# A change to a kernel

A Trainium2 kernel in Tile. Each change is traced through the code before it is run; then its result is given, and at the end why.

## The inputs

From the reference program:

~~~python
D_MODEL = 1024
BATCH = 1
SEQ = 256
DEPTH = 1
CHUNK = 64
CONV_K = 4
GDN_HEADS = D_MODEL // 128
GDN_DK = 128
GDN_DV = 128
GDN_QK = GDN_HEADS * GDN_DK
GDN_V = GDN_HEADS * GDN_DV
GDN_CONV_CH = 2 * GDN_QK + GDN_V
SSD_P = 64
SSD_HEADS = D_MODEL // SSD_P
SSD_G = 2
SSD_N = 128
SSD_INNER = SSD_HEADS * SSD_P
SSD_BC = SSD_G * SSD_N
SSD_CONV_CH = SSD_INNER + 2 * SSD_BC
MIX_WIDTH = GDN_V + SSD_INNER
IN_WIDTH = GDN_CONV_CH + GDN_V + 2 * GDN_HEADS + SSD_INNER + SSD_CONV_CH + SSD_HEADS
N_EXPERTS = 32
TOP_K = 4
D_FF = D_MODEL
SWIGLU_ALPHA = 1.702
SWIGLU_LIMIT = 7.0
EXPERT_BLOCK = 128
EPS = 1e-6
_first_inputs = first_inputs
_narrow_inputs = first_inputs
NSA_HEADS = 8
NSA_KV_GROUPS = 2
NSA_HEADS_PER_GROUP = NSA_HEADS // NSA_KV_GROUPS
NSA_HEAD_DIM = 64
CMP_BLOCK = 32
CMP_STRIDE = 16
CMP_RATIO = CMP_BLOCK // CMP_STRIDE
CMP_HIDDEN = 256
SLC_BLOCK = 64
SLC_TOPK = 16
WINDOW = 512
Q_BLOCK = 128
GLA_HEADS = 4
GLA_KEY_DIM = 64
GLA_VAL_DIM = 128
GLA_RANK = 16
def setup_inputs(seed=0):
    out = dict(first_inputs(seed))
    for name, value in second_inputs(seed + 1).items():
        if name != "x":
            out[name + "_2"] = value
    return out
def setup_inputs(seed=0):
    import zlib
    import numpy as np
    out = dict(_drawn_inputs(seed))
    spreads = {}
    factors = {'ssd_d': 8.0,
     'g_mix_2': 8.0,
     'cmp_pos_k_2': 38.218,
     'cmp_w1_k_2': 4.803,
     'cmp_b1_k_2': 64.0,
     'cmp_w2_k_2': 4.559,
     'cmp_b2_k_2': 64.0,
     'cmp_pos_v_2': 33.275,
     'cmp_b1_v_2': 33.64,
     'cmp_b2_v_2': 33.611,
     'gla_b_a_2': 8.0,
     'gla_norm_g_2': 8.0,
     'g_ffn_2': 5.455,
     'b_grp_2': 64.0,
     'b_exp_2': 24.296,
     'g_final_2': 8.287}
    for name, (base, spread) in spreads.items():
        noise = np.random.default_rng([zlib.crc32(name.encode()), seed]).standard_normal(out[name].shape)
        drawn = base * np.exp(spread * noise) if base else spread * noise
        out[name] = jnp.asarray(drawn.astype(out[name].dtype))
    for name, factor in factors.items():
        out[name] = (out[name] * factor).astype(out[name].dtype)
    return out
~~~

## The kernel

This version passes the check below. Parts that the changes do not touch are left out, as marked.

~~~python
import math
from contextlib import ExitStack
from collections import deque
import numpy as np
import concourse.bass as bass
import concourse.tile as tile
from concourse import mybir
from concourse.bass import ds
from concourse._compat import with_exitstack
F32 = mybir.dt.float32
F32R = mybir.dt.float32r
I32 = mybir.dt.int32
# ... lines 13 to 17 left out
P = 128
T = 256
D = 1024
KD = 8
# ... lines 22 to 32 left out
    same = (row // 64) == (col // 64)
# ... lines 34 to 96 left out
class Stream:
    def __init__(self, nc):
        self.nc = nc
        self.todo, self.live, self.free = deque(), deque(), deque()
        self.held = deque()
# ... lines 102 to 107 left out
    def close(self, pool):
        self.free = deque(f for f in self.free if f[0] is not pool)
        self.out[pool] = sum(f[0] is pool for f in [c[1] for c in self.live] + list(self.held))
# ... lines 111 to 113 left out
        if slot[0] in self.out:
# ... lines 115 to 120 left out
    def add(self, phase, src, shape, parts=None, split=False):
        self.todo.append((phase, src, shape, parts, split))
    def fill(self):
        while self.todo and len(self.live) < self.cap:
            phase, src, shape, parts, split = self.todo[0]
            slot = next((f for f in self.free if phase in f[1]), None)
            if slot is None:
# ... lines 128 to 137 left out
            for i, ps in parts or [(slice(None), src)]:
# ... lines 139 to 148 left out
    def ready(self):
# ... lines 150 to 152 left out
        for i, (v, slot, sp) in enumerate(self.live):
# ... lines 154 to 157 left out
    def _split(self):
        t = self._next(True)
        if t is None:
# ... lines 161 to 185 left out
def run_all(*gens):
    for _ in turns(*gens):
        pass
def turns(*gens):
    gens = list(gens)
    while gens:
        for g in list(gens):
            if next(g, gens) is gens:
# ... lines 194 to 198 left out
def weave(main, *sides):
    due = [0.0] * len(sides)
    for _ in main:
        for i, (g, rate) in enumerate(sides):
            due[i] += rate
            while due[i] >= 1:
                due[i] -= 1
                next(g, None)
def kernel_body(ctx, tc, ins, consts, out):
# ... lines 208 to 213 left out
    ws = Stream(nc)
    def mm(o, l, r, start=True, stop=True):
        return nc.tensor.matmul(o, l, r, start=start, stop=stop)
    def warm(n, ins, src):
        with tc.issue_after(ins.ins):
            pt = bank()
            for _ in range(n):
                mm(pt, C("ident"), src)
    def tt(o, a, b, op=ALU.mult, eng=None):
        (eng or nc.vector).tensor_tensor(o, a, b, op=op)
    def act(o, i, f, **kw):
        nc.scalar.activation(o, i, f, **kw)
# ... lines 226 to 243 left out
    def vectors(st, rows, parts):
# ... lines 245 to 247 left out
        for n, cnt, src in parts:
            SP.dma_start(t[r:r + cnt], (ins[n][0:1] if src is None else src).rearrange("o (r q) -> (o r) q", q=P))
            offs[n] = (no + r, cnt)
            r += cnt
# ... lines 252 to 265 left out
    pA = Sides(tc, "pA", {"a4", "wh", "wl", "vT", "cf", "gb0", "gh", "ssx", "jkx", "ss", "rsv", "rsq", "rs"})
# ... lines 267 to 271 left out
    def split_into(src, hi, lo, eng=None, scale=None):
        if scale is None:
            act(hi, src, AF.Copy)
            tt(lo, src, hi.bitcast(F32), ALU.subtract, eng=eng)
        else:
            act(hi, src, AF.Copy, scale=scale)
            nc.vector.scalar_tensor_tensor(lo, src, scale, hi.bitcast(F32), op0=ALU.mult, op1=ALU.subtract)
    def splitter(pool):
        def f(w):
# ... lines 281 to 283 left out
            for i in range(NSPL):
                c = slice(i * n, (i + 1) * n)
                split_into(w[:, c], hi[:, c], lo[:, c], eng=None if i in k.spd else nc.gpsimd)
            return hi, lo
        return f
    ws.splitter = splitter(pA)
# ... lines 290 to 314 left out
    def row_rms(src, name, pool, jtag="a4", jbufs=None):
        ss = pool.tile([P, 2], F32, tag=name + "ss", name="ss")
        junk = pool.tile([P, D], F32, tag=jtag, bufs=jbufs or NA4, name="junk")
        for t in range(2):
            act(junk, src[:, t], AF.Square, accum_out=ss[:, t:t + 1])
        rs = pool.tile([P, 2], F32, tag=name + "rs", name="rs")
        rstd(rs, ss, 1.0 / D, pool, "rs")
        return rs
    def transpose_mod(dst, src, scale_col, shift_col):
        for kk in range(KD):
            pt = bank()
            for t in range(2):
                nc.tensor.transpose(pt[:, t * P:(t + 1) * P], src[t][:, kk * P:(kk + 1) * P], ident)
            if shift_col is not None:
# ... lines 329 to 339 left out
    def ada_first():
# ... lines 341 to 350 left out
        act(mr, pm, AF.Copy)
# ... lines 352 to 358 left out
    def ada_batch(b):
# ... lines 360 to 364 left out
        for kk in range(KD):
            while not ws.ready():
                yield
            w = ws.get()
            if acc is None:
# ... lines 370 to 386 left out
    for _ in range(NAD):
        next(a0)
# ... lines 389 to 393 left out
    for k2 in range(4):
# ... lines 395 to 398 left out
        act(h32[k2 // 2][:, (k2 % 2) * 2:(k2 % 2) * 2 + 2].rearrange("p a b -> p (a b)"), pt, AF.Copy)
    run_all(a0)
# ... lines 401 to 419 left out
    for n, cnt in (("gdn_a_log", 8), ("ssd_a_log", 16), ("gdn_dt_bias", 8), ("ssd_dt_bias", 16), ("ssd_d", 16)):
        SP.dma_start(rowsA[:, o:o + cnt], ins[n][0:1, :].to_broadcast([P, cnt]))
        ro[n] = rowsA[:, o:o + cnt]
        o += cnt
# ... lines 424 to 426 left out
    for kk in range(KD):
        h = h32[kk // 4][:, kk % 4]
        nc.vector.tensor_scalar(h, h, a1[:, kk:kk + 1], mcol[:, kk:kk + 1], op0=ALU.mult, op1=ALU.add)
        split_into(h, hT[0][:, kk], hT[1][:, kk], eng=nc.gpsimd if kk % 2 else None)
# ... lines 431 to 447 left out
    pB_cm = tc.tile_pool(name="pB", bufs=1, reuse_waits="tile")
    pB = pB_cm.__enter__()
    ps_cm = tc.tile_pool(name="psB", bufs=1, space=PSUM, reuse_waits="tile")
# ... lines 451 to 471 left out
def mixer1(k):
    nc, tc, ws, pA = k.nc, k.tc, k.ws, k.pA
    mm, mm3, tt, act, bank, C, ident = k.mm, k.mm3, k.tt, k.act, k.bank, k.C, k.ident
# ... lines 475 to 520 left out
    tt(es[:, 1], cm[:, 64:96], cm[:, 16:48], ALU.subtract)
# ... lines 522 to 526 left out
    def conv_silu(pj, wc, ct, nct, dst, bias=None):
        y = pA.tile([P, T], F32, tag="cv_y", bufs=2, name="cv_y")
        w = lambda j: wc[:, j * nct + ct:j * nct + ct + 1]
        if bias is None:
            act(y, pj, AF.Copy, scale=w(3))
        else:
            act(y, pj, AF.Identity, scale=w(3), bias=bias)
# ... lines 534 to 588 left out
    def emit(c, pj):
        if c < 8:
            xT = pA.tile([P, T], F32, tag="vT", bufs=2, name="xT")
            conv_silu(pj, cws, c, 12, xT, bias=hb[:, c:c + 1])
            pt = bank()
            for t in range(2):
                nc.tensor.transpose(pt[:, t * P:(t + 1) * P], xT[:, t * P:(t + 1) * P], ident)
                act(xs[t][:, c * P:(c + 1) * P], pt[:, t * P:(t + 1) * P], AF.Copy)
        else:
            conv_silu(pj, cws, c, 12, bc[:, c - 8], bias=hb[:, c:c + 1])
    ada1 = k.ada_batch(1)
    weave(proj_ch(6, emit), (ada1, RA[0]))
    def ssd():
        xdt = [a4(f"xdt{t}") for t in range(2)]
        for t in range(2):
            tt(h3(xdt[t]), h3(xs[t]), dt[:, t, :, None].to_broadcast([P, 16, 64]))
            tt(h3(xs[t]), h3(xs[t]), ro["ssd_d"][:, :, None].to_broadcast([P, 16, 64]), eng=nc.gpsimd)
        xw = a4("xw")
        tt(h3(xw), h3(xdt[0]), es4[:, 1, 0, :, None].to_broadcast([P, 16, 64]), eng=nc.gpsimd)
        yield
        st = a4("st")
        for g in range(2):
# ... lines 611 to 616 left out
            act(st[:, g * 512:(g + 1) * 512], pS, AF.Copy)
# ... lines 618 to 625 left out
        act(e16, C("eye32")[:48, 0:16], AF.Copy)
# ... lines 627 to 630 left out
        act(hl, pt[:48, :T], AF.Copy)
        tt(hl[32:48], pt[32:48, :T], hl[32:48].bitcast(F32), ALU.subtract)
        for g in range(2):
            m = [a4("m") for _ in range(2)]
            for q in range(4):
                pg = bank()
                for i in range(2):
                    h = g * 8 + q * 2 + i
                    mm(pg[:, i * T:(i + 1) * T], e16[:, h:h + 1].to_broadcast([48, P]), hl)
                    for t in range(2):
                        c0 = (q * 2 + i) * P
                        V.scalar_tensor_tensor(m[t][:, c0:c0 + P], pg[:, i * T + t * P:i * T + t * P + P], acum[:, t, h:h + 1],
                                               C("negT"), op0=ALU.subtract, op1=ALU.add)
# ... lines 644 to 671 left out
    def emit_kq(a):
        def f(h, pj):
# ... lines 674 to 676 left out
            for t in range(2):
# ... lines 678 to 680 left out
                if a == 0:
                    act(kd[t][:, h * P:(h + 1) * P], pt[:, t * P:(t + 1) * P], AF.Copy)
# ... lines 683 to 685 left out
    run_all(ada1)
    ys = xs
# ... lines 688 to 697 left out
    def gdn_prep():
        ls = pA.tile([P, 2, 16], F32, name="ls")
        act(ls, ssq, AF.Ln, bias=C("eps"))
# ... lines 701 to 703 left out
        V.scalar_tensor_tensor(rB, ls[:, :, 0:8], -0.5, gam, op0=ALU.mult, op1=ALU.subtract)
# ... lines 705 to 747 left out
        for t in range(2):
            o3 = kd[t].rearrange("p (h d) -> p h d", h=8)
            tt(o3, o3, eK[:, t, :, None].to_broadcast([P, 8, P]), eng=nc.gpsimd)
# ... lines 751 to 772 left out
        for b in (2, 4, 8, 16):
# ... lines 774 to 779 left out
            for hf in range(2):
# ... lines 781 to 783 left out
                tt(Yc[:, H], Yc[:, H], p2[:, :T], ALU.subtract)
# ... lines 785 to 789 left out
        for r in range(4):
            c0 = (r % 2) * 32
            tt(v3(Y)[R4[r], :, c0:c0 + 32], v3(Yc, 32)[R4[r]], b32[R4[r]], eng=nc.gpsimd)
        p1 = bank()
        for c in range(2):
# ... lines 795 to 798 left out
            act(Qc[a], p1[a], AF.Copy)
# ... lines 800 to 812 left out
    def ssd_gate():
        def emit(g, t, pj):
            g2 = twice_silu(pj)
            y = ys[t][:, g * 512:(g + 1) * 512]
            tt(y, y, g2, eng=nc.gpsimd)
            jk = pA.tile([P, 512], F32, tag="t2b", bufs=2, name="jk2")
            act(jk, y, AF.Square, accum_out=ssy[:, t * 2 + g:t * 2 + g + 1])
        yield from proj_wide(2, lambda part, kk, t: hT[part][:, kk, t * P:(t + 1) * P], emit)
# ... lines 821 to 828 left out
    def ssd_cat():
        for c in range(8):
# ... lines 831 to 834 left out
            act(cf, pt[:, :T], AF.Copy, scale=colv("ssd_norm_g")[:, c:c + 1])
# ... lines 836 to 839 left out
    def out_part(i, t, pj):
# ... lines 841 to 843 left out
        tt(x[:, t, sl], x[:, t, sl], d, ALU.add, eng=nc.gpsimd)
    ssd_out = proj_wide(2, lambda part, kk, t: cats[kk // 4][part][:, kk % 4, t * P:(t + 1) * P], out_part)
    vt = []
    def emit_v(h, pj):
# ... lines 848 to 852 left out
        for t in range(2):
            nc.tensor.transpose(pt[:, t * P:(t + 1) * P], vT[:, t * P:(t + 1) * P], ident)
            act(vt[t][:, h * P:(h + 1) * P], pt[:, t * P:(t + 1) * P], AF.Copy)
# ... lines 856 to 858 left out
    run_all(fill)
    S = a4("S")
# ... lines 861 to 871 left out
    def gdn_steps():
        for n in range(4):
# ... lines 874 to 880 left out
            for hg in range(2):
# ... lines 882 to 890 left out
                for h in HG[hg]:
                    V.scalar_tensor_tensor(r[R, ms(h)], pk[R, ms(h)], eA[R, t, h:h + 1], vt[t][R, h * P:(h + 1) * P], op0=ALU.mult, op1=ALU.subtract)
                for h in HG[hg]:
                    act(oq[Rx, ms(h)], pq[Rx, ms(h)], AF.Copy, scale=eC[Rx, t, h:h + 1])
# ... lines 895 to 897 left out
            for hg in range(2):
# ... lines 899 to 902 left out
                act(vn[R], pv[R], AF.Copy, scale=1.0 if n == 0 else -1.0)
# ... lines 904 to 938 left out
    run_all(fill, ada2)
# ... lines 940 to 967 left out
    l = lambda part, kk, t: catg[kk // 4][part][:, kk % 4, t * P:(t + 1) * P]
    run_all(proj_wide(1, l, emit.wide))
    run_all(proj_tok(2, l, lambda i, pj: emit(i + 2, pj)))
# ... lines 971 to 996 left out
def moe1_chunks(ws, ins):
    gu, dn = ins["moe_w_gu"], ins["moe_w_down"]
    for p in range(17):
        if p < 16:
            for kk in range(KD):
                for e in (2 * p, 2 * p + 1):
                    ws.add("B", gu[0, e, kk * P:(kk + 1) * P, :], (2048,))
# ... lines 1004 to 1012 left out
def router_logits(k, pool, add, tile, rw, n):
# ... lines 1014 to 1026 left out
    def turn(i):
# ... lines 1028 to 1033 left out
        for j in range(2):
            xT = tile()
            if j:
                k.act(xT, pt[:, T:], AF.Copy)
# ... lines 1038 to 1044 left out
    def logits(dst, bias):
        lT = tile()
        k.act(lT[:n], pl[:n, :T], AF.Copy)
        ss = pool.tile([P, 2], F32, name="ss")
        nc.vector.tensor_reduce(ss, ssx, axis=AX.X, op=ALU.add)
        k.rstd(k.rs2, ss, 1.0 / D, pool, "rs")
# ... lines 1051 to 1053 left out
        for t in range(2):
            nc.vector.scalar_tensor_tensor(dst[:, t], pt[:, t * P:t * P + n], k.rs2[:, t:t + 1], bias, op0=ALU.mult, op1=ALU.add)
    return emit, logits
def slots_of(k, pool, sel, pos):
    pp = k.bank()
    k.mm(pp[:, 0:64], k.C("strict"), sel.rearrange("p t e -> p (t e)"), stop=False)
    i = k.mm(pp[:, 32:64], k.Cb("ones"), sel[:, 0], start=False)
# ... lines 1061 to 1063 left out
    k.nc.vector.tensor_scalar(off, sel, -1e4, 1e4, op0=ALU.mult, op1=ALU.add)
    k.tt(pos, off, pp[:, :64].rearrange("p (t e) -> p t e", t=2), ALU.add)
def rounds_of(k, pool, sel, S):
    V = k.nc.vector
    E = P // S
    ng = 32 // E
    pp = k.bank()
    k.mm(pp[:, 0:32], k.Cb("ones"), sel[:, 0], stop=False)
    k.mm(pp[:, 0:32], k.Cb("ones"), sel[:, 1], start=False)
    gm = pool.tile([1, 3 * ng], F32, name="gm")
    V.tensor_reduce(gm[:, 0:ng], pp[0:1, 0:32].rearrange("p (g e) -> p g e", e=E), axis=AX.X, op=ALU.max)
    V.memset(gm[:, ng:2 * ng], 0.0)
    for c in range(1, T // S):
        V.scalar_tensor_tensor(gm[:, ng:2 * ng], gm[:, 0:ng], float(S * c), gm[:, ng:2 * ng], op0=ALU.is_gt, op1=ALU.add)
    V.tensor_reduce(gm[:, 2 * ng:2 * ng + 1], gm[:, ng:2 * ng], axis=AX.X, op=ALU.max)
    V.tensor_scalar(gm[:, 2 * ng:2 * ng + 1], gm[:, 2 * ng:2 * ng + 1], 0.0, float(ng), op0=ALU.is_gt, op1=ALU.mult)
    extra = pool.tile([1, ng], I32, name="extra")
    V.tensor_copy(extra, gm[:, ng:2 * ng])
    any_ = pool.tile([1, 1], I32, name="any")
    V.tensor_copy(any_, gm[:, 2 * ng:2 * ng + 1])
    return any_, extra
def down_rows(f):
    return slice(f // 2 * 256 + f % 2, (f // 2 + 1) * 256, 2)
class Moe:
    def __init__(self, k, pool, perm, acol, scol, pos, Gw, gate, F, S):
        self.__dict__.update(locals())
        x = k.x
        self.xo = pool.tile([P, 2, D], F32, name="xo")
        if perm:
            tiles = lambda a: a.rearrange("q t (p d) -> q t d p", d=KD)
        else:
            tiles = lambda a: a.rearrange("q t (d p) -> q t d p", p=P)
# ... lines 1096 to 1102 stand in the diff
        self.bias = None
        self.tick = lambda: None
    def select(self, ne, pos, base=None):
        k, pool, nc, S = self.k, self.pool, self.k.nc, self.S
        sel = pool.tile([P, 2, 4, 64], F32, tag="sel", bufs=1, name="sel").rearrange("p t a b -> p t (a b)")[:, :, :ne * S]
        s4 = sel.rearrange("p t (e s) -> p t e s", s=S)
        sh = [P, 2, ne, S]
        io = self.iota[:, None, None, :].to_broadcast(sh)
        pb = pos[:, :, :, None].to_broadcast(sh)
        for t in range(2):
            if base is None:
                k.tt(s4[:, t], io[:, t], pb[:, t], ALU.is_equal)
            else:
                nc.vector.scalar_tensor_tensor(s4[:, t], io[:, t], base, pb[:, t], op0=ALU.add, op1=ALU.is_equal)
        return sel
    def weigh(self, ne, sel, Gw):
        k, pool, nc, S = self.k, self.pool, self.k.nc, self.S
        s4 = sel.rearrange("p t (e s) -> p t e s", s=S)
        sg = pool.tile([P, 2, 4, 64], F32, tag="g1", bufs=2, name="sg").rearrange("p t a b -> p t (a b)")[:, :, :ne * S]
        for t in range(2):
            k.tt(sg[:, t].rearrange("p (e s) -> p e s", s=S), s4[:, t], Gw[:, t, :, None].to_broadcast([P, ne, S]))
        pt = k.bank()
        nh = ne * S // P
        for h in range(nh):
            for t in range(2):
                nc.tensor.transpose(pt[:, (h * 2 + t) * P:(h * 2 + t + 1) * P], sg[:, t, h * P:(h + 1) * P], k.ident)
        sgT = pool.tile([P, 2, T], F32, tag="sgT", bufs=2, name="sgT")
        k.act(sgT[:, :nh].rearrange("p h t -> p (h t)"), pt[:, :nh * T], AF.Copy)
        return sgT
    def over_rms(self, dst, sel):
        k = self.k
        k.act(dst[:, 0], sel[:, 0], AF.Copy, scale=k.rs2[:, 0:1])
        k.nc.vector.tensor_scalar(dst[:, 1], sel[:, 1], k.rs2[:, 1:2], None, op0=ALU.mult)
        return dst
    def gather(self, xe, rs, c0, n):
        k = self.k
        c = slice(c0, c0 + n)
        for d in range(KD):
            if n == P or d % 2 == 0:
                pg = k.bank()
            o = pg[:, d % 2 * T:d % 2 * T + n]
            for t in range(2):
                k.mm(o, self.src2[:, t, d], rs[:, t, c], start=(t == 0), stop=(t == 1))
            if self.scol is not None:
                k.act(xe[:, d, c], o, AF.Identity, scale=self.acol[:, d:d + 1], bias=self.scol[:, d:d + 1])
            else:
                k.act(xe[:, d, c], o, AF.Copy, scale=self.acol[:, d:d + 1])
            yield
    def xe_tile(self):
        return self.pool.tile([P, KD, T], F32, tag="xe", bufs=1, name="xe")
    def two_groups(self, q):
        ne = 2 * self.E
        es = slice(q * ne, (q + 1) * ne)
# ... lines 1156 to 1170 stand in the diff
                    for e in range(self.E):
                        k.mm(gu[j][S * e:S * e + S], xe[:, kk, x0 + S * e:x0 + S * e + S], w.gu(kk, j, e),
                             start=(kk == 0), stop=(oh is None and kk == KD - 1))
            w.step_done()
            self.tick()
        if oh is not None:
            for j in range(nj):
                r = slice(j // 2 * 64, j // 2 * 64 + 64)
                k.mm(gu[j], oh[r], self.bias[r, j % 2 * 512:j % 2 * 512 + 512], start=False)
        return gu
    def transposes(self, a):
        k = self.k
        nf = self.F // P
        aT = self.pool.tile([P, nf, P], F32, tag="aT", bufs=2, name="aT")
        for h in range(nf // 4):
            pt = k.bank()
            for i in range(4):
                f = h * 4 + i
                k.nc.tensor.transpose(pt[:, i * P:(i + 1) * P], a[:, down_rows(f)], k.ident)
            dst = aT[:, h * 4:h * 4 + 4].rearrange("p f s -> p (f s)")
            if h == 0:
                k.act(dst, pt, AF.Copy)
            else:
                k.nc.vector.tensor_copy(dst, pt)
        return aT
# ... lines 1196 to 1206 left out
        ys = self.pool.tile([P, 2, 512], F32, tag="ys", bufs=1, name="ys")
# ... lines 1208 to 1210 left out
    def scale_out(self, o, y, n):
        if self.gate is None:
            self.k.act(o, y, AF.Copy)
        else:
            self.k.tt(o, y, self.gate[:, n * 512:(n + 1) * 512])
    def down_last(self, aT, w, sgT, after):
        k, S = self.k, self.S
        nf = self.F // P
        ys = self.pool.tile([P, 2, 512], F32, tag="ys", bufs=1, name="ys")
        for n in range(2):
            y = k.bank("y", 2)
            for f0 in range(0, nf, w.lfs):
                w.lstep()
                for f in range(f0, f0 + w.lfs):
                    for e in range(self.E):
                        i = k.mm(y[S * e:S * e + S], aT[:, f, S * e:S * e + S], w.ldn(f, e), start=(f == 0), stop=(f == nf - 1))
                w.lstep_done()
                if WARM4[S == 32] and (n == 0 or f < nf - 1):
                    k.warm(WARM4[S == 32], i, k.ca[:, 0:512])
            self.scale_out(ys[:, n], y, n)
            self.combine(ys, sgT, (n,))
            after(n)
    def combine(self, ys, sgT, ns=(0, 1)):
        k = self.k
        for n in ns:
            for t in range(2):
                pc = k.bank()
# ... lines 1238 to 1260 stand in the diff
            if p == self.ng:
                self.down_last(prev[0], w, prev[1], after)
                return
            if prev is not None:
                ys = self.down(prev[0], w)
            if p < self.ng:
                aT = self.transposes(a)
            if prev is not None:
                self.combine(ys, prev[1])
            hook(p)
            prev = (aT, sgT[:, p % 2])
            if more:
                sgT = sgT2
    def rest(self, cnt, w):
        k, nc, tc, pool, S, E, ng = self.k, self.k.nc, self.k.tc, self.pool, self.S, self.E, self.ng
        any_, extra = cnt
        base = pool.tile([P, 1], F32, name="base")
        r_any = nc.values_load(any_, min_val=0, max_val=ng)
        with tc.For_i(0, r_any, 1) as g:
            nc.vector.memset(base, float(S))
            r = nc.values_load(extra[0:1, ds(g, 1)], min_val=0, max_val=T // S)
            with tc.For_i(0, r, 1):
                pd = pool.tile([P, 2, E], F32, tag="pd", bufs=1, name="pd")
                nc.vector.tensor_copy(pd, self.pos[:, :, ds(g * E, E)])
                gd = pool.tile([P, 2, E], F32, tag="gd", bufs=1, name="gd")
                nc.vector.tensor_copy(gd, self.Gw[:, :, ds(g * E, E)])
                sel = self.select(E, pd, base)
                xe = pool.tile([P, 1024], F32, tag="a", name="xr").rearrange("p (k n) -> p k n", k=KD)
                sgT = self.weigh(E, sel, gd)
                run_all(self.gather(xe, self.over_rms(sel, sel), 0, P))
                w.group = g
                gu = self.gate_up(xe, 0, w, self.onehot(g) if self.bias is not None else None)
                aT = self.transposes(self.act_fn(gu))
                self.combine(self.down(aT, w), sgT[:, 0])
                nc.vector.tensor_scalar(base, base, float(S), None, op0=ALU.add)
class Ring1:
    def __init__(self, ws):
        self.ws = ws
    def blocks(self, nj):
        return [([kk], range(nj)) for kk in range(KD)]
    def step(self):
        self.t = [self.ws.get() for _ in range(2)]
    def gu(self, kk, j, e):
        return self.t[e][:, j * 512:(j + 1) * 512]
    def step_done(self):
        self.ws.done(2)
    fs = 2
    def dstep(self):
        self.t = [self.ws.get() for _ in range(2)]
    def dn(self, f, n, e):
        c0 = f % 2 * 1024 + n * 512
        return self.t[e][:, c0:c0 + 512]
    def dstep_done(self):
        self.ws.done(2)
    lfs = 2
    def lstep(self):
        self.t = self.ws.get()
    def ldn(self, f, e):
        return self.t[:, 2 * e + f % 2]
    def lstep_done(self):
        self.ws.done()
class Load1:
    def __init__(self, k, pool, ins):
        self.k, self.pool, self.gu_w, self.dn_w = k, pool, ins["moe_w_gu"], ins["moe_w_down"]
    def load(self, src):
        self.t = self.pool.tile([P, 2, 512], F32, tag="ys", bufs=1, name="wr")
        self.k.nc.sync.dma_start(self.t, src.rearrange("e p n -> p e n"))
    def gu(self, kk, j, e):
        if e == 0:
            self.load(self.gu_w[0, ds(self.group * 2, 2), kk * P:(kk + 1) * P, j * 512:(j + 1) * 512])
        return self.t[:, e]
    def dn(self, f, n, e):
        if e == 0:
            self.load(self.dn_w[0, ds(self.group * 2, 2), down_rows(f), n * 512:(n + 1) * 512])
        return self.t[:, e]
    fs = 1
    def blocks(self, nj):
        return [([kk], range(nj)) for kk in range(KD)]
    def step(self):
        pass
    step_done = dstep = dstep_done = step
def onehot1(m):
    def f(p):
        oh = m.pool.tile([P, P], F32R, tag="oh", bufs=2, name="oh")
        for e in range(2):
            src = m.eye[:, 2 * p + e:2 * p + e + 1] if isinstance(p, int) else m.eye[:, ds(p * 2 + e, 1)]
            m.k.nc.vector.tensor_copy(oh[:, e * 64:(e + 1) * 64], src.to_broadcast([P, 64]))
        return oh
    return f
def act1(m):
    def f(gu):
        k, V, pool = m.k, m.k.nc.vector, m.pool
        a = pool.tile([P, 1024], F32, tag="a", name="a")
        for j in range(2):
            g = pool.tile([P, 512], F32, tag="g1", bufs=2, name="g")
            V.tensor_scalar(g, gu[j], 7.0, None, op0=ALU.min)
            k.act(g, g, AF.Silu, scale=1.702)
            u = pool.tile([P, 512], F32, tag="u1", name="u")
            V.tensor_scalar(u, gu[2 + j], 7.0, -7.0, op0=ALU.min, op1=ALU.max)
            V.scalar_tensor_tensor(a[:, j * 512:(j + 1) * 512], u, 1.0, g, op0=ALU.add, op1=ALU.mult)
        return a
    return f
def block1_moe(k, pool, more):
    nc, ins, ws, mm, tt, act, C = k.nc, k.ins, k.ws, k.mm, k.tt, k.act, k.C
    V, x = nc.vector, k.x
    lg = k.lg
    bsrc = pool.tile([P, 1024], F32, tag="a", name="bsrc")
    for i in range(4):
# ... lines 1369 to 1376 stand in the diff
    mr = pool.tile([P, 2, 32], F32, name="mr")
    G = pool.tile([P, 2, 32], F32, name="G")
    gs = pool.tile([P, 2], F32, name="gs")
    for t in range(2):
        V.max(t8[:, t], lg[:, t])
    V.tensor_scalar(nm, t8[:, :, 0], -1.0, None, op0=ALU.mult)
    V.memset(t8[:, :, 4:8], -3.0e38)
    for t in range(2):
        V.match_replace(mr[:, t], t8[:, t], lg[:, t], -2.0e38)
        act(G[:, t], lg[:, t], AF.Exp, bias=nm[:, t:t + 1])
    sel = pool.tile([P, 2, 32], F32, name="selm")
    V.tensor_scalar(sel, mr, -2.0e38, None, op0=ALU.is_equal)
    pos = pool.tile([P, 2, 32], F32, name="pos")
    slots_of(k, pool, sel, pos)
    tt(G, G, sel)
    V.tensor_reduce(gs, G, axis=AX.X, op=ALU.add)
    V.reciprocal(gs, gs)
    tt(G, G, gs[:, :, None].to_broadcast([P, 2, 32]))
    Gw = pool.tile([P, 2, 32], F32, name="Gw")
    V.tensor_scalar(Gw, G, 1.0 / 1.702, None, op0=ALU.mult)
    m = Moe(k, pool, False, k.a2, k.mcol[:, 16:24], pos, Gw, k.gb[1], 1024, 64)
    m.bias = bgu
    m.eye = C("eye32")
    m.onehot, m.act_fn = onehot1(m), act1(m)
    def hook(p):
        if p == SWAP1 - 3:
            ws.close(k.ring1)
        if p == SWAP1:
            assert ws.closed(k.ring1)
            k.ring1_cm.__exit__(None, None, None)
            k.p2_cm = k.tc.tile_pool(name="p2", bufs=1, reuse_waits="tile", side="right")
            k.p2 = k.p2_cm.__enter__()
            tmp = lambda sh, n, dt=F32: pool.tile(sh, dt, tag="a" if sh[1:] == [1024] else n, name=n)
            k.loads2 = mixer2_loads(k, k.p2, tmp)
            m.tick = lambda: next(k.loads2, None)
        if p == BIAS1:
            bd = pool.tile([32, 1024], F32, tag="a", name="bd")
            nc.sync.dma_start(bd, ins["moe_b_down"][0])
            pt = k.bank()
            for t in range(2):
                nc.tensor.transpose(pt[:32, t * P:(t + 1) * P], G[:, t], k.ident)
            GT = pool.tile([32, T], F32, name="GT")
            V.tensor_copy(GT, pt[:32, :T])
            for t in range(2):
                for n in range(2):
                    pb = k.bank()
                    sl = slice(n * 512, (n + 1) * 512)
                    mm(pb, GT[:, t * P:(t + 1) * P], bd[:, sl])
# ... lines 1425 to 1432 stand in the diff
    def cols(w, c0, n):
        for c in range(c0, c0 + n, 256):
            ws.add("C", w[:, c:c + 256].rearrange("(k p) n -> p k n", p=P), (8, 256), split=True)
    def wide(w, c):
        for r in (0, 512):
            ws.add("C", w[r:r + 512, c:c + 512].rearrange("(k p) n -> p k n", p=P), (4, 512), split=True)
    cols(w, 768, 512)
    wide(w, 0)
    cols(w, 512, 256)
    gla = [w[:, c:c + 256].rearrange("(k p) n -> p k n", p=P) for c in (1304, 1560)]
    gla += [w[r:r + 512, 1816:2328].rearrange("(k p) n -> p k n", p=P) for r in (0, 512)]
    for i in range(4):
        ws.add("C", gla[i], (8, 256) if i < 2 else (4, 512), split=True)
        ws.add("C", ins[f"cmp_w1_{'kv'[i // 2]}_2"][0, (i % 2) * 1024:(i % 2 + 1) * 1024, :].rearrange("(k p) n -> p k n", p=P), (8, 256))
    cols(w, 2344, 2560)
    wn, wg = ins["w_proj_nsa_2"][0], ins["w_proj_gla_2"][0]
    for c in (0, 512):
        ws.add("C", None, (4, 512), [(slice(64 * g, 64 * g + 64), wn[256 * g:256 * g + 256, c:c + 512].rearrange("(j d) n -> d j n", d=64)) for g in range(2)], split=True)
    for c in (0, 512):
        ws.add("C", wg[:, c:c + 512].rearrange("(k p) n -> p k n", p=P), (4, 512), split=True)
    wide(ins["w_out_2"][0], 0)
    cols(ins["w_out_2"][0], 512, 512)
def mixer2_loads(k, p2, tmp):
    nc, ins, tt, act, C = k.nc, k.ins, k.tt, k.act, k.C
    V, Q = nc.vector, nc.sync
# ... lines 1458 to 1483 left out
    for n, cnt in (("g_mix_2", 8), ("g_ffn_2", 8), ("gla_norm_g_2", 4), ("cmp_b1_k_2", 2), ("cmp_b1_v_2", 2)):
        Q.dma_start(sb[r:r + cnt], ins[n].rearrange("o (r q) -> (o r) q", q=P))
        yield
        c.off[n] = (r, cnt)
        r += cnt
# ... lines 1489 to 1522 left out
    k.split_into(wsm, *c.wsm, eng=nc.gpsimd)
# ... lines 1524 to 1528 left out
    c.gu = p2.tile([P, KD], F32, name="gu")
    tt(c.gu, c.col[:, 0:8], c.col[:, 56:64])
# ... lines 1531 to 1539 left out
    V.tensor_scalar(kq, kq, 12582912.0, None, op0=ALU.subtract)
# ... lines 1541 to 1552 left out
    act(c.cos, ang, AF.Sin, scale=-1.0, bias=C("halfpi"))
# ... lines 1554 to 1556 left out
def mixer2(k, pool):
    nc, ins, ws, mm, mm3, tt, act, bank, C = k.nc, k.ins, k.ws, k.mm, k.mm3, k.tt, k.act, k.bank, k.C
# ... lines 1559 to 1564 left out
    ws.splitter = k.splitter(pool)
# ... lines 1566 to 1573 left out
    for n in range(2):
        sl = slice(n * 512, n * 512 + 512)
        for t in range(2):
            act(xf[t], x[:, t, sl], AF.Square, accum_out=s12[:, 0, t, n:n + 1])
            tt(xf[t], x[:, t, sl], c2.fg[:, sl], eng=None if n else nc.gpsimd)
# ... lines 1579 to 1587 left out
    k.rstd(r12, ss.rearrange("p a t -> p (a t)"), 1.0 / D, pool, "rs", eps=(EPS, 0.0))
# ... lines 1589 to 1592 left out
    uT = lambda part, kk: uh[part][kk // 4][:, kk % 4]
    for kk in range(KD):
# ... lines 1595 to 1597 left out
        split_into(pt[:, :T], uT(0, kk), uT(1, kk), scale=c2.gu[:, kk:kk + 1])
# ... lines 1599 to 1616 left out
    def proj_tok(n, emit, l=None):
        l = l or (lambda part, kk, t: uT(part, kk)[:, t * P:(t + 1) * P])
# ... lines 1619 to 1645 left out
    act(al[0:16], pa[0:16, :T], AF.Copy)
# ... lines 1647 to 1654 left out
    def gla_decay():
# ... lines 1656 to 1659 left out
        V.scalar_tensor_tensor(la, pl.rearrange("p (t d) -> p t d", t=2), -1.0, c2.ba[:, None, :].to_broadcast([P, 2, 256]), op0=ALU.mult, op1=ALU.subtract)
# ... lines 1661 to 1663 left out
        for j in range(2):
# ... lines 1665 to 1669 left out
            act(bT[:, j], pb[:, :T], AF.Copy, scale=-1.0 / 16.0)
        yield
    def rope(dst, src, ti, sc=None):
        n = src.shape[0]
        nh = src.shape[1]
# ... lines 1675 to 1677 left out
        a, b = src[:, :, 0:32], src[:, :, 32:64]
# ... lines 1679 to 1682 left out
        tt(dst[:, :, 0:32], t1, t2, ALU.subtract)
# ... lines 1684 to 1690 left out
    def emit_kv(b, pj):
        p3 = pj.rearrange("p (t n) -> p t n", t=2)
        act(vsw[:, b], p3[:, :, 128:256], AF.Copy)
# ... lines 1694 to 1698 left out
        act(kT[:, b], pt[:, :T], AF.Copy)
# ... lines 1700 to 1705 left out
    def emit_q(_, t, pj):
# ... lines 1707 to 1711 left out
        act(qT[:, :, t * P:(t + 1) * P], pt.rearrange("p (j q) -> p j q", j=4), AF.Copy)
    kc = tl([P, 2, 256], "p2", 4, "kc")
    def emit_c(i, pj):
        act(kc, pj.rearrange("p (t n) -> p t n", t=2), AF.Copy)
    u = lambda part, kk, t: uT(part, kk)[:, t * P:(t + 1) * P]
# ... lines 1717 to 1719 left out
    def compress():
# ... lines 1721 to 1729 left out
        for i, n in enumerate(("k", "v")):
            for g in range(2):
                src = pft[:, (i * 2 + g) * P:(i * 2 + g + 1) * P].rearrange("p (n m) -> p m n", m=8)
                for hf in range(2):
                    ms = slice(hf * 8, hf * 8 + 8)
                    tt(fl[:, i, ms, g * 15:g * 15 + 15], src[:, :, hf:hf + 15], colb(f"cmp_pos_{n}_2")[:, ms, None].to_broadcast([P, 8, 15]), ALU.add)
        yield
        ph = bank()
        for i in range(2):
            for hf in range(2):
                while not ws.ready():
# ... lines 1741 to 1748 left out
        for i in range(2):
            act(hs[i], ph[:, i * 256:(i + 1) * 256], AF.Copy)
# ... lines 1751 to 1786 left out
    def attention():
        onT.extend(tl([P, 4, T], "a4", NC4, "onT", dt=F32R) for _ in range(2))
        for t in range(2):
# ... lines 1790 to 1801 left out
            tt(sc, sc, st[:, 0, :, None].to_broadcast([P, 8, 15]), ALU.subtract)
# ... lines 1803 to 1813 left out
            act(pT, pt[:120, :P], AF.Copy)
# ... lines 1815 to 1820 left out
            for b in range(2):
                sm = tl([P, 8], "sm", 2)
                pT = [[tl([P, 4, P], "p2", 4) for _ in range(nt)] for _ in range(2)]
                for hh in range(0, 4, per):
# ... lines 1825 to 1830 left out
                    for g in range(2):
# ... lines 1832 to 1838 left out
                        for i in range(per):
                            act(s3[:, i], s3[:, i], AF.Exp, bias=mx[:, i:i + 1], accum_out=sm[:, h0 + i:h0 + i + 1])
# ... lines 1841 to 1843 left out
                        tt(s3, s3, sh[:, :, None].to_broadcast([P, per, nk]), eng=nc.gpsimd)
                        yield
                    for g in range(2):
# ... lines 1847 to 1850 left out
                        for kt in range(nt):
                            dst = pT[g][kt][:, hh:hh + per].rearrange("p h q -> p (h q)")
                            src = pt[:, kt * per * P:(kt + 1) * per * P]
                            if kt:
                                V.tensor_copy(dst, src)
                            else:
                                act(dst, src, AF.Copy)
# ... lines 1858 to 1864 left out
            act(onT[0][:, :, tq], po.rearrange("p (j q) -> p j q", j=4), AF.Copy)
            tt(onT[1][:, :, tq], po.rearrange("p (j q) -> p j q", j=4), onT[0][:, :, tq].bitcast(F32), ALU.subtract)
# ... lines 1867 to 1870 left out
    def emit_gqk(i, pj):
        act((qg, kg)[i].rearrange("p j t -> p (j t)"), pj, AF.Copy, scale=(0.125, 1.0)[i])
    def emit_gv(_, t, pj):
        act(gv[t], pj, AF.Copy)
    og = [tl([P, 512], name=f"og{t}") for t in range(2)]
    def gla():
        at = [tl([P, 4, P], "at", 3) for _ in range(2)]
# ... lines 1878 to 1880 left out
        for m in (128, 64, 32, 16, 8, 4, 2, 1, 0):
            if m:
# ... lines 1883 to 1887 left out
                for j in range(2):
                    tt(zz[:, j, :, 0], ref[:, j], bb[:, j, :, 0], ALU.subtract)
                    tt(zz[:, j, :, 1], bb[:, j, :, 1], ref[:, j], ALU.subtract)
# ... lines 1891 to 1893 left out
                for j in range(2):
                    tt(zz[:, j, :, 0], zz[:, j, :, 0], kb[:, j, :, 0], eng=nc.gpsimd)
# ... lines 1896 to 1962 left out
    run_all(side, side2)
# ... lines 1964 to 1978 left out
    run_all(proj_ch(2, emit_a, nk=4, rhs=lambda part, kk: onT[part][:, kk]))
    run_all(proj_ch(2, emit_b, nk=4, rhs=lambda part, kk: glT[part][:, kk]))
# ... lines 1981 to 1983 left out
    l = lambda part, kk, t: mx[kk // 4][part][:, kk % 4, t * P:(t + 1) * P]
    run_all(proj_wide(1, l, emit.wide))
    run_all(proj_tok(2, lambda i, pj: emit(i + 2, pj), l))
# ... lines 1987 to 2003 left out
class Ring2:
    def __init__(self, ws):
        self.ws = ws
    def blocks(self, nj):
        return [(range(4 * h, 4 * h + 4), [j]) for h in range(2) for j in range(nj)]
    def step(self):
        self.t = [self.ws.get() for _ in range(4)]
    def gu(self, kk, j, e):
        return self.t[e][:, kk % 4 * 512:(kk % 4 + 1) * 512]
    def step_done(self):
        self.ws.done(4)
    fs = 2
    def dstep(self):
        self.t = [self.ws.get() for _ in range(4)]
    def dn(self, f, n, e):
        c0 = f % 2 * 1024 + n * 512
        return self.t[e][:, c0:c0 + 512]
    def dstep_done(self):
        self.ws.done(4)
    lfs = 1
    def lstep(self):
        self.t = self.ws.get()
    def ldn(self, f, e):
        return self.t[:, e]
    def lstep_done(self):
        self.ws.done()
class Load2:
    def __init__(self, k, pool, ins):
        self.k, self.pool = k, pool
        self.w = (ins["w_gate_2"], ins["w_up_2"])
        self.dn_w = ins["w_down_2"]
    def load(self, src):
        self.t = self.pool.tile([P, 2, 512], F32, tag="ys", bufs=1, name="wr")
        self.k.nc.sync.dma_start(self.t, src.rearrange("e p n -> p e n"))
    def gu(self, kk, j, e):
        if e % 2 == 0:
            self.load(self.w[j][0, ds(self.group * 4 + e, 2), kk::KD, :])
        return self.t[:, e % 2]
    def dn(self, f, n, e):
        if e % 2 == 0:
            self.load(self.dn_w[0, ds(self.group * 4 + e, 2), down_rows(f), n * 512:(n + 1) * 512])
        return self.t[:, e % 2]
    fs = 1
    def blocks(self, nj):
        return [([kk], range(nj)) for kk in range(KD)]
    def step(self):
        pass
    step_done = dstep = dstep_done = step
def act2(m):
    def f(gu):
# ... lines 2054 to 2056 left out
        k.act(g, gu[0], AF.Silu)
        k.tt(a, g, gu[1])
        return a
    return f
def block2_moe(k, pool, more):
    nc, ins, mm, tt, act, C = k.nc, k.ins, k.mm, k.tt, k.act, k.C
# ... lines 2063 to 2072 left out
    tt(pg[:, :, 0:4], g8[:, :, 0:4], t8[:, :, 0:1].to_broadcast([P, 2, 4]), ALU.subtract)
# ... lines 2074 to 2093 left out
    for t in range(2):
        V.match_replace(mr[:, t], t8[:, t], le[:, t], -2.0e38)
        act(G[:, t], le[:, t], AF.Exp, bias=nm[:, t:t + 1])
    sel = pool.tile([P, 2, 32], F32, name="selm")
    V.tensor_scalar(sel, mr, -2.0e38, None, op0=ALU.is_equal)
    tt(G, G, sel)
    gs = pool.tile([P, 2], F32, name="gs")
    V.tensor_reduce(gs, G, axis=AX.X, op=ALU.add)
    tt(gs, gs, pg[:, :, 4])
    V.reciprocal(gs, gs)
    tt(G, G, gs[:, :, None].to_broadcast([P, 2, 32]))
    pos = pool.tile([P, 2, 32], F32, name="pos")
    slots_of(k, pool, sel, pos)
    m = Moe(k, pool, True, k.gcp, None, pos, G, None, 512, 32)
    m.act_fn = act2(m)
    gf = k.gb[1]
    def hook(p):
        if p == 1:
            nc.sync.dma_start(gf, ins["g_final_2"][None, :].to_broadcast([P, D]))
    ss = pool.tile([P, 2, 2], F32, name="ss")
    xg = []
    def after(n):
        if n == 0:
            xg.append(m.xe_tile().rearrange("p a b -> p (a b)").rearrange("p (t d) -> p t d", t=2))
        sl = slice(n * 512, (n + 1) * 512)
# ... lines 2119 to 2127 stand in the diff
    k.rstd(rs, s2, 1.0 / D, pool, "rs")
    o = k.out.rearrange("(t p) d -> p t d", p=P)
    for n in range(2):
        sl = slice(n * 512, (n + 1) * 512)
        for t in range(2):
            if t:
                act(xg[0][:, t, sl], xg[0][:, t, sl], AF.Copy, scale=rs[:, t:t + 1])
            else:
                V.tensor_scalar(xg[0][:, t, sl], xg[0][:, t, sl], rs[:, t:t + 1], None, op0=ALU.mult)
            nc.sync.dma_start(o[:, t, sl], xg[0][:, t, sl])
def softplus(k, dst, src, pool, tags=("sp_e", "sp_u", "sp_z", "sp_d"), bufs=(1, 1, 1, 1)):
    nc, tt, act = k.nc, k.tt, k.act
    V = nc.vector
    sh = list(src.shape)
    e = pool.tile(sh, F32, tag=tags[0], bufs=bufs[0], name="sp_e")
    u = pool.tile(sh, F32, tag=tags[1], bufs=bufs[1], name="sp_u")
    z = pool.tile(sh, F32, tag=tags[2], bufs=bufs[2], name="sp_z")
    V.scalar_tensor_tensor(e, src, -1.0, src, op0=ALU.mult, op1=ALU.min)
    act(e, e, AF.Exp)
    V.tensor_scalar(u, e, 1.0, None, op0=ALU.add)
    act(z, u, AF.Ln)
    d = pool.tile(sh, F32, tag=tags[3], bufs=bufs[3], name="sp_d")
    V.tensor_scalar(d, u, 1.0, None, op0=ALU.is_equal)
    tt(z, z, d, ALU.add)
    V.scalar_tensor_tensor(u, u, -1.0, d, op0=ALU.add, op1=ALU.add)
# ... lines 2153 to 2155 left out
    V.scalar_tensor_tensor(dst, src, 0.0, z, op0=ALU.max, op1=ALU.add)
# ... lines 2157 to 2195 left out
    arrays, ins, consts = {}, {}, {}
# ... lines 2197 to 2209 left out
~~~

## The check

Each version is built for the chip and then run in the instruction-level simulator with its race detector on. The run must end, and the outputs must be finite and agree with the reference within bounds. A version can fail by a data race, a semaphore race, a deadlock, NaN or inf, wrong values, a read of memory that it has not written, or a refusal by the build. The simulator fills memory that was never written with NaN and refuses most reads of bytes that still belong to an earlier tile. Tile gives a tile its slot at its first write; tiles of one tag take their slots in the order in which the code first writes them, while other ready work may be reordered; a deadlock over slots is found when the kernel is built.

## Change 1, to the kernel above

~~~diff
--- before.py
+++ after.py
@@ -1096,7 +1096,7 @@
         src = tiles(x)
         self.src2 = self.xo.rearrange("q t (d p) -> q t d p", p=P)
         for t in range(2):
-            k.nc.gpsimd.tensor_copy(self.src2[:, t], src[:, t])
+            k.act(self.src2[:, t], src[:, t], AF.Copy)
         self.E = P // S
         self.ng = 32 // self.E
         self.iota = k.C("iota64")[:, :S]
@@ -1156,15 +1156,11 @@
         sel = self.select(ne, self.pos[:, :, es])
         sgT = self.weigh(ne, sel, self.Gw[:, :, es])
         return self.over_rms(sel, sel), sgT
-    def gate_up(self, xe, x0, w, oh, pre=None):
+    def gate_up(self, xe, x0, w, oh):
         k, S = self.k, self.S
         nj = 2 * self.F // 512
         gu = [k.bank("gu", 4) for _ in range(nj)]
-        ready = 0
         for kks, js in w.blocks(nj):
-            while pre and ready <= kks[-1]:
-                next(pre)
-                ready += 1
             w.step()
             for kk in kks:
                 for j in js:
@@ -1238,23 +1234,23 @@
                 k.last = k.mm(pc, sgT[:, t * P:(t + 1) * P], ys[:, n])
                 sl = slice(n * 512, (n + 1) * 512)
                 k.tt(k.x[:, t, sl], k.x[:, t, sl], pc, ALU.add)
-    def run(self, w, hook, after=lambda n: None):
+    def begin(self):
         ne = 2 * self.E
         sel = self.select(ne, self.pos[:, :, :ne])
         rs = self.over_rms(self.pool.tile([P, 2, T], F32, tag="g1", bufs=2, name="selr"), sel)
         xe = self.xe_tile()
-        pre = self.gather(xe, rs, 0, P)
-        sgT = prev = None
+        run_all(self.gather(xe, rs, 0, 2 * P))
+        return xe, self.weigh(ne, sel, self.Gw[:, :, :ne])
+    def run(self, w, hook, first, after=lambda n: None):
+        xe, sgT = first
+        prev = None
         for p in range(self.ng + 1):
             more = p % 2 == 1 and p < self.ng - 1
             if more:
                 rs, sgT2 = self.two_groups(p // 2 + 1)
             if p < self.ng:
-                gu = self.gate_up(xe, (p % 2) * P, w, self.onehot(p) if self.bias is not None else None, None if p else pre)
+                gu = self.gate_up(xe, (p % 2) * P, w, self.onehot(p) if self.bias is not None else None)
                 a = self.act_fn(gu)
-                if p == 0:
-                    run_all(pre, self.gather(xe, rs, P, P))
-                    sgT = self.weigh(ne, sel, self.Gw[:, :, :ne])
             if more:
                 xe = self.xe_tile()
                 run_all(self.gather(xe, rs, 0, 2 * P))
@@ -1369,8 +1365,11 @@
         nc.sync.dma_start(bsrc[32 * i:32 * i + 32], ins["moe_b_gu"][0, :, i // 2 * 1024:i // 2 * 1024 + 1024])
     bgu = pool.tile([P, 1024], F32R, name="bgu")
     act(bgu, bsrc, AF.Copy)
-    for r in (slice(32, 64), slice(96, 128)):
-        tt(bgu[r], bsrc[r], bgu[r].bitcast(F32), ALU.subtract, eng=nc.gpsimd)
+    def second_part():
+        for r in (slice(32, 64), slice(96, 128)):
+            tt(bgu[r], bsrc[r], bgu[r].bitcast(F32), ALU.subtract)
+            yield
+    part = second_part()
     more()
     t8 = pool.tile([P, 2, 8], F32, name="t8")
     nm = pool.tile([P, 2], F32, name="nm")
@@ -1425,8 +1424,11 @@
                     d = pool.tile([P, 512], F32, tag="g1", bufs=2, name="d")
                     tt(d, pb, k.gb[1][:, sl])
                     tt(x[:, t, sl], x[:, t, sl], d, ALU.add)
-    m.rest(rounds_of(k, pool, sel, 64), Load1(k, pool, ins))
-    m.run(Ring1(ws), hook)
+    cnt = rounds_of(k, pool, sel, 64)
+    first = m.begin()
+    run_all(part)
+    m.rest(cnt, Load1(k, pool, ins))
+    m.run(Ring1(ws), hook, first)
     run_all(k.loads2)
 def mixer2_chunks(ws, ins):
     w = ins["w_in_2"][0]
@@ -2119,9 +2121,11 @@
         for t in range(2):
             act(pool.tile([P, 512], F32, tag="g1", bufs=2, name="jk"), x[:, t, sl], AF.Square, accum_out=ss[:, t, n:n + 1])
             tt(xg[0][:, t, sl], x[:, t, sl], gf[:, sl], eng=None if n else nc.gpsimd)
-    m.rest(rounds_of(k, pool, sel, 32), Load2(k, pool, ins))
+    cnt = rounds_of(k, pool, sel, 32)
+    first = m.begin()
+    m.rest(cnt, Load2(k, pool, ins))
     more()
-    m.run(Ring2(k.ws), hook, after)
+    m.run(Ring2(k.ws), hook, first, after)
     s2 = pool.tile([P, 2], F32, name="s2")
     rs = pool.tile([P, 2], F32, name="rs")
     tt(s2, ss[:, :, 0], ss[:, :, 1], ALU.add)
~~~

### Trace

1. The diff, hunk by hunk.
 - `Moe.__init__`: the copies of x into `src2` (tile `xo`) move from `gpsimd.tensor_copy` to `k.act(..., AF.Copy)`.
 - `gate_up`: the `pre` argument and the `next(pre)` calls go.
 - `begin` is new and holds `sel` (tag "sel", bufs 1), `selr` (tag "g1", bufs 2), `xe` (bufs 1), one full gather and `weigh` (tags "g1" and "sgT"). `run` takes `first`.
 - `block1_moe`: the subtraction on `bgu` rows 32:64 and 96:128 becomes the generator `second_part`, on VectorE.
 - Tail of block 1: `rounds_of`, `begin`, `run_all(part)`, `rest`, `run`.
 - Tail of block 2: `rounds_of`, `begin`, `rest`, `more()`, `run`.

2. The `src2` copy. Output `[P, 8, 128]` and input are both F32 in SBUF; in block 2 the input is `"q t (p d) -> q t d p"`, an element step of 8 along the partition. Dim 0 remains the partition, so the access is legal for ScalarE. A Copy without scale from F32 to F32 changes no value, and the Trainium skill's ScalarE page lists copy among the functions that stand in every table set. The write to `xo` precedes the gather's matmuls in the code, and Tile draws that dependency.

3. Can `rest` now spoil what `begin` produced? `rest` ends in `combine`, which writes `k.x`. The gather reads `self.src2`, a separate tile filled in `__init__`, and `k.rs2`, `pos` and `Gw`, which the printed lines of `rest` only read. The old code gathered after `rest`, the new before, and both read the same bytes. The copy's read of x stands before `combine`'s write, a WAR edge that Tile tracks.

4. Shapes in `begin`. Block 1: S=64, E=2, ne=4, ne*S=256. Block 2: S=32, E=4, ne=8, ne*S=256. `selr` `[P, 2, 256]` is filled by `over_rms`: half 0 by ScalarE, half 1 by VectorE. `sel` keeps its unscaled 0/1 values because the destination is `selr`, so `weigh(ne, sel, ...)` sees what the old p == 0 branch gave it. nh = 256//128 = 2, so both halves of `sgT` are written.

5. The gather with n = 256, where formerly two passes of 128 ran. d=0 takes a bank, o = `pg[:, 0:256]`; d=1 reuses it with o = `pg[:, 256:512]`; d=6 and d=7 do the same in a fourth bank. Question: does the `start` at d=1 harm d=0's sums? The PSUM page of the Trainium skill says that the first-matmul flag clears written-bits over the bank and leaves data. Group d=0 has already had its t=1 matmul, so nothing accumulates onto it later. Its evacuation by ScalarE and d=1's matmul share a bank; Tile serializes two engines in one bank of a tensor. All columns 0:256 of `xe` for d = 0..7 are written before `run` starts.

6. Slots. "xe" has one slot: `begin` writes it, and its last readers are the matmuls of `gate_up` at p=0 and p=1. Does `rest` ask for it in between? Its `xr` has tag "a", and the printed lines request no "xe". At p=1, `self.xe_tile()` comes after `gate_up(xe, 128, ...)`, so the release stands ahead of the new write. Block 2's `after(0)` asks for "xe" at p == ng, behind the final `gate_up`. No cycle there.

7. "sgT" has two slots. `first` holds one through p=0 and p=1, until `combine(ys, prev[1])` at p=2. The loop body of `rest` requests one `sgT` per trip and consumes it in its own `combine`; the second slot serves it. At p=1 `two_groups` takes the slot `rest` has freed. At p=3 the next tile takes the first's slot, whose last reader was the combine at p=2. Block 1 has ng=16, and the last `more` is at p=13 (p < 15): the rotation is the same. Block 2 has ng=8, the last at p=5.

8. "sel" and "g1". `begin`'s `sel` is last read by `weigh`, before `rest` writes its own. "g1": `selr` ends with the gather's matmuls, `sg` with the transposes. In code order: `selr`, `sg`, then in the loop of block 1 `sg`, `g`, `g`; each older one has all its readers earlier in the code. Nothing of "g1" or "sel" must survive the loop.

9. The deferred subtraction. Who reads `bgu` first? `gate_up` via `self.bias`, from `rest` when `oh` is given. `run_all(part)` stands before `m.rest`, and `begin` reads no bias. Both yields are passed: trip one does 32:64, trip two 96:128, then the generator ends. The tail of `turns` is left out. Operands: `bsrc[r]` and `bgu[r]` both start at partition 32, then both at 96, so the two SBUF inputs share a quadrant and the held/hang rule of the Trainium skill's VectorE page is not reached. Output and second input are the same bytes with the same pattern, both 4 bytes wide.

10. Does `bsrc` survive until then? It is of tag "a". `rounds_of`, `slots_of` and `begin` request no "a"; `rest`'s `xr` and `a` come after `run_all(part)`. The body of `more()` is left out, and whether it takes an "a" tile is not decided on the page; nothing printed suggests it. Tile retains the slot until the late reader is done.

11. Calls and names. `gate_up` has two printed callers, both with four arguments. `run` no longer uses `ne`, `sel` or `pre`; `rs` is set in the same `if more` as its use, and p=0 does not need it. `begin` touches neither `ws` nor the "gu" and "y" banks, so weight order is unchanged; its PSUM comes from `k.bank()`, released by each evacuation. `cnt` keeps `any_` and `extra`, whose tags no printed line of `begin` requests.

12. Weighing. The riskiest new accesses are `xe` and `sgT`, held across the dynamic loops of `rest`; `xr` on tag "a" and the second "sgT" slot close that. Next is the late read of `bsrc`, closed by `run_all(part)` standing before the next printed "a" tile, with `more()` unseen. No value, order or slot is found broken, so the forecast is a pass.

Verdict before the run: it passes the check (chance of passing: 86 in 100).

### Result

The version passed the check. It also gave the right result on a Trainium2 chip.

## Why change 1 passed

A near version deadlocked:

~~~text
DeadlockException: Deadlock detected!
Tile wr_4725 (needed by I-4726, InstDMACopy from kernel.py::1323) is waiting for a slot of tag 'ys' of pool 'pB' (bufs=1); all of that tag's slots are held by wr_4721.
Tile xr_4671 (needed by I-4685, InstActivation from kernel.py::225) is waiting for a slot of tag 'a' of pool 'pB' (bufs=1); all of that tag's slots are held by bsrc_4502.
Tile ps_g_4690 (needed by I-4691, InstMatmult from kernel.py::216) is waiting for a slot of tag 'g' of pool 'psB' (bufs=2); all of that tag's slots are held by ps_g_4682, ps_g_4686.
If the tiles on a line above must be live at the same time, raise bufs= for their tag or give some of them another tag.
[cut]
~~~

From that version to this one:

~~~diff
--- before.py
+++ after.py
@@ -1398,5 +1398,4 @@
     m.eye = C("eye32")
     m.onehot, m.act_fn = onehot1(m), act1(m)
-    m.tick = lambda: next(part, None)
     def hook(p):
         if p == SWAP1 - 3:
@@ -1428,4 +1427,5 @@
     cnt = rounds_of(k, pool, sel, 64)
     first = m.begin()
+    run_all(part)
     m.rest(cnt, Load1(k, pool, ins))
     m.run(Ring1(ws), hook, first)
~~~

The weakest place is the life of `bsrc`, a tile of tag "a". `second_part` now reads it late, in `tt(bgu[r], bsrc[r], ...)`, and `rest` asks for the same tag for `xr`. `run_all(part)` stands between `first = m.begin()` and `m.rest(...)`, so both subtractions, and with them the last reads of `bsrc`, come before the first write of `xr`.

The near version lacks that line and has `m.tick = lambda: next(part, None)`. `tick` is called in `gate_up` after `w.step_done()`, and `rest` calls `gate_up` after its gather has written `xr`. The gather's activation therefore waited for a slot that `bsrc` held: `bsrc` was written before the loops of `rest` and read inside them, so it kept its slot until they end. The message says so: `xr_4671` waits on tag 'a', "held by bsrc_4502". The other two lines likely follow from it: the activations that empty the gather's banks cannot write `xr`, so `ps_g_4682` and `ps_g_4686` stay held, and the matmuls of `gate_up` that read `xr` cannot run, so the weight tile `wr_4721` is not consumed and `wr_4725` gets no 'ys' slot.

The rule: a tile gets its slot at its first write, and where that write stands inside a dynamic loop, the slot's older tile, if it was written before the loop, must not still be read inside it.

The trace in hindsight. The forecast was right. Step 10 decided it, with step 9: `bsrc` is last read in `run_all(part)`, before `rest` writes `xr`. The near version's message confirms that `xr` and `bsrc` compete for tag 'a'.

Step 12 ranks wrongly in putting `xe` and `sgT` before the late read of `bsrc`: the tag "a" slot is the one that locked in the near version. What it says of how each is closed holds: `xr` on tag "a" leaves the "xe" slot alone, and `run_all(part)` protects `bsrc`.

The counts in steps 4, 5 and 7 recompute correctly: 256 columns, two halves, last `more` at p=13 and p=5.

Step 9 rested on the unseen tail of `turns`, step 10 on the unseen body of `more()`; the pass settles both for this build, and the slot cycles doubted in steps 6 to 8.

To carry over. When a read of a pooled tile is deferred, for instance into a generator, find the next first write of a tile with the same tag that needs this tile's slot and, to be safe, check that the generator is drained before it in code order, and before the whole loop where that write stands in a dynamic-loop body.
